# A change to a kernel

A Trainium2 kernel in Tile. Each change is traced through the code before it is run; then its result is given, and at the end why.

## The inputs

From the reference program:

~~~python
D_MODEL = 1024
BATCH = 1
SEQ = 256
DEPTH = 1
D_MIX = D_MODEL
D_CONV = D_MIX // 2
CONV_GROUPS = 8
D_GLA = D_MIX - D_CONV
GLA_HEADS = 4
HEAD_V = D_GLA // GLA_HEADS
HEAD_K = HEAD_V // 2
D_GLA_K = GLA_HEADS * HEAD_K
GATE_RANK = 16
GATE_NORMALIZER = 16.0
CHUNK = 64
D_FF = 2816
CONV_WIDTH = 3
EPS = 1e-6
SPLIT_SIZES = (D_CONV, D_CONV, D_CONV,
               D_GLA_K, D_GLA_K, D_GLA, D_GLA,
               GATE_RANK, GATE_RANK)
D_IN = sum(SPLIT_SIZES)
DEPTH_2 = 2
HEAD_DIM = 64
N_HEADS_TOTAL = D_MODEL // HEAD_DIM
N_HEADS_FOX = N_HEADS_TOTAL // 2
N_HEADS_SB = N_HEADS_TOTAL - N_HEADS_FOX
N_HEADS_SWA = N_HEADS_TOTAL
N_KV_SWA = max(1, N_HEADS_SWA // 8)
WINDOW = 128
Q_BLOCK = 128
ROPE_THETA = 500000.0
ROPE_DIM = HEAD_DIM // 4
D_FF_2 = ((8 * D_MODEL // 3 + 127) // 128) * 128
N_EXPERTS = 8
TOP_K = 2
D_FF_EXPERT = 7 * D_MODEL // 2
D_PLE = 256
LN_EPS = 1e-5
N_EVEN = (DEPTH_2 + 1) // 2
N_ODD = DEPTH_2 // 2
DEEPNORM_ALPHA = (2.0 * DEPTH_2) ** 0.25
def setup_inputs(seed=0):
    out = dict(first_inputs(seed))
    for name, value in second_inputs(seed + 1).items():
        if name != "x":
            out[name + "_2"] = value
    return out
def setup_inputs(seed=0):
    import zlib
    import numpy as np
    out = dict(_drawn_inputs(seed))
    spreads = {}
    factors = {'gate_bias_fwd': 3.655, 'gate_bias_bwd': 3.135, 'c_sinks_2': 7.821, 'router_b_2': 6.476}
    for name, (base, spread) in spreads.items():
        noise = np.random.default_rng([zlib.crc32(name.encode()), seed]).standard_normal(out[name].shape)
        drawn = base * np.exp(spread * noise) if base else spread * noise
        out[name] = jnp.asarray(drawn.astype(out[name].dtype))
    for name, factor in factors.items():
        out[name] = (out[name] * factor).astype(out[name].dtype)
    return out
~~~

## The kernel

This version passes the check below. Parts that the changes do not touch are left out, as marked.

~~~python
from contextlib import ExitStack
import numpy as np
import concourse.bass as bass
import concourse.tile as tile
from concourse import mybir
from concourse._compat import with_exitstack
F32 = mybir.dt.float32
F32R = mybir.dt.float32r
I32 = mybir.dt.int32
AF = mybir.ActivationFunctionType
ALU = mybir.AluOpType
AX = mybir.AxisListType
PSUM = bass.MemoryType.PSUM
P = 128
T = 256
D = 1024
NB = D // P
NFF = 2816 // P
NE = 8
# ... lines 20 to 24 left out
GW = 2048
# ... lines 26 to 28 left out
def lanes():
# ... lines 30 to 33 left out
    for n in range(len(many) + LAG + 1):
# ... lines 35 to 38 left out
        steps += [(what, *b) for what, b in step if b is not None]
# ... lines 40 to 56 left out
for _p, _l in (
# ... lines 58 to 61 left out
    ("moe", (("iota", 128), ("before", 64), ("at_place", 64), ("index", 64))),
# ... lines 63 to 70 left out
def _const_arrays():
# ... lines 72 to 84 left out
    put("index", np.tile(np.arange(8), 8)[None, :])
# ... lines 86 to 142 left out
def _pack_inputs(x):
# ... lines 144 to 169 left out
    moe_gu = a["moe_w_gate_up_2"][0].reshape(NE, 4, 2, P, 2, 7, 2, 256)
    moe_gu = cu(moe_gu.transpose(0, 5, 1, 3, 2, 6, 4, 7)).reshape(NE * 28, P, GW)
# ... lines 172 to 175 left out
    return {
# ... lines 177 to 196 left out
        "moe_gu": moe_gu, "moe_dn": moe_dn,
    }
@with_exitstack
def block_kernel(ctx: ExitStack, tc: tile.TileContext, A: dict, out: bass.AP):
    nc = tc.nc
    V, S, TE = nc.vector, nc.scalar, nc.tensor
    RAW, MORE, LATE, HALVES, AHEAD = 5, 9, 1, 4, 3
    fix = ctx.enter_context(tc.tile_pool(name="fix", bufs=1))
    rawp = ctx.enter_context(tc.tile_pool(name="raw", bufs=RAW))
    hlp = ctx.enter_context(tc.tile_pool(name="hl", bufs=HALVES))
    st = ctx.enter_context(tc.tile_pool(name="st", bufs=2))
    gbctx = tc.tile_pool(name="gb", bufs=1, side="right")
    gbp = gbctx.__enter__()
    tctx = tc.tile_pool(name="tmp", bufs=3, side="right")
    tmp = tctx.__enter__()
    mmp = ctx.enter_context(tc.tile_pool(name="mmp", bufs=4, space=PSUM))
# ... lines 213 to 219 left out
    yctx = tc.tile_pool(name="yp", bufs=1, side="right")
# ... lines 221 to 243 left out
    def SM(name, k=None):
        a, b = SMALL.at[name]
        src, o = (small1, 0) if b <= cut else (small2, cut)
        return src[:, a - o:b - o] if k is None else src[:, a - o + k:a - o + k + 1]
# ... lines 248 to 252 left out
    queue = [("w_in", g) for g in range(12)] + [("w_out", g) for g in (0, 2, 1, 3)]
    queue += [("w_up", g) for g in range(22)] + [("w_down", g) for g in range(12)]
    queue += [("ab_in", g) for g in range(12)] + [("ab_out", g) for g in (0, 2, 1, 3)]
    queue += [("ffn_gu", g) for g in range(22)] + [("ffn_dn", g) for g in range(12)]
    queue += [("ple_p", 0)] + [("ple_g", g) for g in range(4)]
    queue += [("c_qkv", g) for g in range(5)] + [("c_out", g) for g in (0, 2, 1, 3)]
    N_OF = dict(moe_gu=28, moe_dn=14)
    def expert_granules(what, e, j, static=False):
        key, n = dict(up=("moe_gu", 4), down=("moe_dn", 2))[what]
        return [(key, (e, n * j + g) if e and not static else e * N_OF[key] + n * j + g) for g in range(n)]
    moe_queue = [g for step in lanes() for g in expert_granules(*step)]
    queue += moe_queue[:6] + [("rep", 6)] + moe_queue[6:-12] + [("rep", 8), ("ple_p", 1)] + moe_queue[-12:]
    rooms = [("room", 0), ("room", 1), ("room_r", 0), ("room_r", 1)]
    queue += rooms + [("ple_g", g) for g in range(4, 8)]
    rest_queue = []
    for half in range(2):
        blocks = [(e, j) for e in range(4 * half, 4 * half + 4) for j in range(7)]
        for up, down in zip(blocks + [None], [None] + blocks):
            for what, block in (("up", up), ("down", down)):
                if block is not None:
# ... lines 273 to 275 left out
    class Stream:
        def __init__(self, queue, pool, depth):
            self.q, self.at, self.raws, self.used = queue, 0, [], {}
            self.halves = []
            for i, kg in enumerate(queue):
                if kg[0] not in ("rep", "room", "room_r"):
                    self.halves += [(i, 0)] if kg in short else [(i, 0), (i, 1)]
            self.first = {}
            for n, (i, h) in enumerate(self.halves):
                self.first.setdefault(i, n)
            self.parts, self.whole = [], 0
            self.live, self.finished = 0, set()
            self.as_is = {i for i, (key, g) in enumerate(queue) if isinstance(g, tuple) and g[0] % 2}
            self.hold = len(queue)
            self.early = [i for i, kg in enumerate(queue) if kg == ("ple_p", 1)]
            self.taken = set(self.early)
            self.pools = [(pool, depth)]
            self.turn = None
            self.cap = len(queue)
            self.stop = len(self.halves)
            self.fine = set()
        def pool_of(self, i):
            if self.turn is None or i < self.turn:
                return 0
            i = (i - self.turn) % (RAW + MORE + LATE)
            return 1 if i < MORE else 0 if i < MORE + RAW else 2
        def load(self):
            while len(self.raws) < self.cap:
# ... lines 304 to 321 left out
        def other(self, item):
            self.load()
            return self.raws[self.q.index(item)]
        def finish(self, i):
            self.finished.add(i)
            j = self.whole
            while j < len(self.q):
# ... lines 329 to 334 left out
        def split(self, upto):
            while len(self.parts) < min(upto, self.stop):
                n = len(self.parts)
                i, h = self.halves[n]
# ... lines 339 to 353 left out
                if n + 1 == len(self.halves) or self.halves[n + 1][0] != i:
                    self.finish(i)
                self.load()
        def split_early(self):
            self.split(self.first[self.early[0]] + 2)
        def take(self, key):
            while self.q[self.at][0] in ("rep", "room", "room_r") or self.at in self.taken:
# ... lines 361 to 363 left out
            assert self.q[self.at][0] == key, (self.q[self.at], key)
            self.at += 1
            return Granule(self, self.at - 1)
    class Granule:
        def __init__(self, stream, i):
            self.s, self.i, self.n = stream, i, stream.first[i]
        def get(self, h):
            self.s.split(self.n + h + 1 + AHEAD)
            if self.i in self.s.as_is:
                self.s.load()
                return self.s.raws[self.i][:, h * GW // 2:(h + 1) * GW // 2]
            return self.s.parts[self.n + h]
        def free(self, h):
            if self.i not in self.s.as_is:
                self.s.live -= 1
            elif h == 1:
                self.s.finish(self.i)
    expert_at = {}
    ordered = [False]
    def keep(ins):
        return tc.keep_in_program_order(ins) if ordered[0] else ins
    main = Stream(queue, rawp, RAW)
    main.fine |= {0, 1}
# ... lines 387 to 394 stand in the diff
        def __init__(self, h, l):
            self.h, self.l = h, l
    class Split:
        def __init__(self, pool, n, name, tag=None):
            if isinstance(tag, tuple):
                self.h, self.l = (pool.tile([P, n, T], F32R, name=name, tag=t) for t in tag)
                return
            if tag is not None:
                both = pool.tile([P, n, 2, T], F32R, name=name, tag=tag)
                self.h, self.l = both[:, :, 0], both[:, :, 1]
                return
            self.h = pool.tile([P, n, T], F32R, name=name + "_h")
            self.l = pool.tile([P, n, T], F32R, name=name + "_l")
        def put(self, k, src, n=1, parts=slice(0, P)):
            dst_h, dst_l = self.h[parts, k:k + n], self.l[parts, k:k + n]
            S.activation(dst_h, src, AF.Copy)
            V.tensor_tensor(dst_l, src, dst_h, op=ALU.subtract)
    put_off = []
    def flush():
        while put_off:
            todo, put_off[:] = list(put_off), []
            for f in todo:
                f()
    def flush_once():
        todo, put_off[:] = list(put_off), []
        for f in todo:
            f()
    def proj(key, kb, a, evac, n=512):
        nm = n // P
        banks = [mmp.tile([P, 2, T], F32, name="mm") for _ in range((nm + 1) // 2)]
        step = GW // n
        for k0 in range(0, kb, step):
            yield from _part(granule(key), banks, a, k0, min(step, kb - k0), kb, n, evac)
    def _part(g, banks, a, k0, nk, kb, n, evac):
        nm = n // P
        per = GW // 2 // n
        for half in range(0, nk, per):
            hi, lo = g.get(half // per)
            for m in range(nm):
                for k in range(half, min(nk, half + per)):
                    c = (k - half) * n + m * P
                    mm3(banks[m // 2][:, m % 2], hi[:, c:c + P], lo[:, c:c + P],
# ... lines 437 to 441 left out
                if m % 2 == 1 or m == nm - 1:
                    flush_once()
                    if k0 + half + per >= kb:
                        evac(m // 2, banks[m // 2])
                    yield
    def _tok(gs, a, kb, evac):
        for tt in range(2):
            ts_ = slice(tt * P, tt * P + P)
            for g, banks, k0, nk, u in gs:
                for half in range(0, nk, 2):
                    hi, lo = g.get(half // 2)
                    for k in range(half, half + 2):
                        w = slice((k - half) * 512, (k - half) * 512 + 512)
                        mm3(banks[tt], a.h[:, k0 + k, ts_], a.l[:, k0 + k, ts_], hi[:, w], lo[:, w],
# ... lines 456 to 458 left out
                    flush_once()
                    if k0 + half + 2 == kb:
                        evac(u, tt, banks[tt])
                    yield
    def proj_tok(key, kb, a, evac, u=0, pair=None):
        banks = [mmp.tile([P, 512], F32, name="mm") for _ in range(2)]
        n = (kb + 3) // 4
        i = 0
        while i < n:
            gs = []
            for q in range(i, min(n, i + (2 if i == pair else 1))):
                gs.append((granule(key), banks, 4 * q, min(4, kb - 4 * q), u))
            yield from _tok(gs, a, kb, evac)
            i += len(gs)
    def proj_cross(key, a, evac):
        banks = [None, None]
        for u in range(2):
            banks[u] = [mmp.tile([P, 512], F32, name="mm") for _ in range(2)]
            yield from _tok([(granule(key), banks[u], 0, 4, u)], a, NB, evac)
        yield from _tok([(granule(key), banks[u], 4, 4, u) for u in range(2)], a, NB, evac)
    def run(*gens):
        for g in gens:
            for _ in g:
                pass
    class Fill:
        def __init__(self, *gens):
            self.gens = list(gens)
        def step(self, n=1):
            while n and self.gens:
                try:
                    next(self.gens[0])
# ... lines 490 to 492 left out
        def drain(self):
            run(*self.gens)
# ... lines 495 to 499 left out
    def table(func):
# ... lines 501 to 504 left out
        for ins in latest:
            tc.add_manual_dep(load.ins, ins.ins.name, mybir.DependencyInfo(
                mybir.DependencyClass.NoSync, mybir.DependencyReason.DATA), reason="table")
        latest[:] = [load]
    def rsqrt(v, n, which, name, scale=1.0, while_=None):
        y = st.tile([P, n], F32, name=name + "_y")
        keep(V.tensor_scalar(y, v, scale, (EPS, LN_EPS)[which], op0=ALU.mult, op1=ALU.add))
        nc.gpsimd.tensor_tensor(y, y, minus_half[:, :n], op=ALU.pow)
        if while_ is not None:
# ... lines 514 to 540 left out
    def turn_in(tt, then, halves=(0, 1)):
        for h in halves:
            def turn(h=h):
                ps = atp.tile([P, 4, P], F32, name="xT", tag="at")
                for i in range(4):
                    TE.transpose(ps[:, i], X[:, tt, (4 * h + i) * P:(4 * h + i + 1) * P], ident)
                then(h, ps)
            put_off.append(turn)
# ... lines 549 to 554 left out
    def split_in(a, tt, halves=(0, 1)):
        turn_in(tt, split_half(a, tt), halves)
    class PreNorm:
# ... lines 558 to 577 left out
        def factor(self, pool, v, scale, between=None):
            r = rsqrt(v, 2, 0, "rms", scale)
            if between is not None:
# ... lines 581 to 612 left out
    V.tensor_tensor(wlr_l, wlr, wlr_h, op=ALU.subtract)
    main.cap = 2
    main.load()
    nc.sync.dma_start(X, A["x"].rearrange("t p d -> p t d"))
    main.cap = len(queue)
    main.load()
# ... lines 619 to 626 left out
    with tc.tile_pool(name="gla", bufs=1, side="right") as gp, tc.tile_pool(name="gla2", bufs=2, side="right") as gp2:
# ... lines 628 to 662 left out
        for k in range(NB):
            mm3(plr[:32, :T], wlr_h[:, k * 32:k * 32 + 32], wlr_l[:, k * 32:k * 32 + 32],
# ... lines 665 to 667 left out
        for tt in range(2):
# ... lines 669 to 672 left out
        V.tensor_tensor(R2, R, R, op=ALU.mult)
# ... lines 674 to 677 left out
        for tt in range(2):
# ... lines 679 to 757 left out
        def head_out(h, sm_):
# ... lines 759 to 763 left out
            for d in range(2):
                for c in range(4):
                    s = state[d][c]
                    if s is None:
# ... lines 768 to 773 left out
            put_off.append(lambda: so.add(h, q[:, 0], C("inv_e")))
        prev = None
        for h in range(4):
            sm_ = scores(h)
            F.step(1)
            if prev is not None:
# ... lines 780 to 788 left out
    with tc.tile_pool(name="mo", bufs=1, side="right") as mo:
# ... lines 790 to 805 left out
    hctx = tc.tile_pool(name="hid", bufs=1, side="right")
    hid = hctx.__enter__()
    h_ = Split(hid, NFF, "hid")
    with tc.tile_pool(name="cgv", bufs=2, side="right") as cgp:
# ... lines 810 to 823 left out
        first = [mmp.tile([P, 512], F32, name="mm") for _ in range(2)]
        u0 = hid.tile([P, 2, 512], F32, name="u0")
        def evac_first(u, tt, ps):
# ... lines 827 to 830 left out
            if tt == 1:
# ... lines 832 to 839 left out
                put_off.append(back)
        r_R = []
        conv_evac_0 = conv_evac(0)
        for tt in range(2):
            pn.square(tt)
        run(proj_tok("w_up", NB, a, evac_first, pair=0))
        R = r_R[0][1]
        for j in range(1, 11):
# ... lines 848 to 851 left out
            run(proj("w_up", NB, a, evac))
    a = Split(inp, NB, "a")
    with tc.tile_pool(name="mo", bufs=1, side="right") as mo:
        evac = post_rms(1, mo, "y", lambda tt: split_in(a, tt))
        for u in range(2):
            run(proj_tok("w_down", NFF, h_, evac, u, pair=4 if u else None))
    hctx.__exit__(None, None, None)
    tctx.__exit__(None, None, None)
    class LayerNorm:
        def __init__(self, row, then, func, gb=gb, src=None):
            self.src = src
            if row is not None:
# ... lines 864 to 870 left out
        def sums(self, u, tt):
            src = X if self.src is None else self.src
# ... lines 873 to 880 left out
                ordered[0] = (tt == 0)
        def mean(self, tt):
            mv = st.tile([P, 2], F32, name="ln_mv")
            keep(V.bn_aggr(mv, self.st[:, tt]))
            return rsqrt(mv[:, 1:2], 1, 1, "ln", while_=lambda: self.centre(tt, mv))
        def centre(self, tt, mv):
            for u in range(2):
                cs = slice(u * 512, u * 512 + 512)
                src = X if self.src is None else self.src
                keep(V.scalar_tensor_tensor(X[:, tt, cs], src[:, tt, cs], mv[:, 0:1], self.gb[:, 0, cs],
                                            op0=ALU.subtract, op1=ALU.mult))
        def scale(self, tt, r):
            for u in range(2):
                cs = slice(u * 512, u * 512 + 512)
                keep(V.scalar_tensor_tensor(X[:, tt, cs], X[:, tt, cs], r, self.gb[:, 1, cs],
                                            op0=ALU.mult, op1=ALU.add))
# ... lines 897 to 903 stand in the diff
                hi, lo = g.get(k)
                for u in range(2):
                    w = slice(u * 512, u * 512 + 512)
# ... lines 907 to 918 stand in the diff
                t = self.pool.tile([P, 512], F32, name="sg", tag="sg", bufs=2)
                step = 512 // pieces if (u, tt) == (1, 1) else 512
                for c in range(0, 512, step):
                    w, cs = slice(c, c + step), slice(u * 512 + c, u * 512 + c + step)
                    act(t[:, w], ps[:, w], AF.Sigmoid)
                    V.tensor_tensor(t[:, w], t[:, w], self.pp[:, tt, cs], op=ALU.mult)
                    V.tensor_tensor(X[:, tt, cs], X[:, tt, cs], t[:, w], op=ALU.add)
                    then(u, tt, cs)
            for u in range(2):
                yield from proj_tok("ple_g", NB, a, evac, u, pair=0)
    def pipelined(n, first, second, third, fill):
        held = {}
        for i in range(n + 1):
            if i < n:
                held[i] = first(i)
# ... lines 934 to 943 left out
    yctx = tc.tile_pool(name="yp", bufs=1, side="right")
    yp = yctx.__enter__()
    o_ = Split(yp, NB, "y2")
    with tc.tile_pool(name="att", bufs=1, side="right") as ap_, tc.tile_pool(name="att2", bufs=3, side="right") as aw:
# ... lines 948 to 966 left out
        run(proj_tok("ab_in", NB, a, to_tok(vt), pair=0))
        run(proj("ab_in", NB, a, to(qT, 0.125)))
# ... lines 969 to 972 left out
        V.tensor_tensor(wfa_l, wfa, wfa_h, op=ALU.subtract)
        pf = bank()
        for k in range(NB):
            mm3(pf[:8, :T], wfa_h[:, k * 8:k * 8 + 8], wfa_l[:, k * 8:k * 8 + 8], a.h[:, k], a.l[:, k],
# ... lines 977 to 985 left out
        V.tensor_tensor(lfT, lfT, ft, op=ALU.subtract)
# ... lines 987 to 990 left out
        for tt in range(2):
# ... lines 992 to 1012 left out
        def softmax_rows(ss, extra=None, mx=None):
            sm = aw.tile([P, 2], F32, name="sm")
            if mx is None:
# ... lines 1016 to 1019 left out
            if extra is None:
# ... lines 1021 to 1026 left out
            if extra is not None:
# ... lines 1028 to 1138 left out
    hctx = tc.tile_pool(name="hid", bufs=1, side="right")
    hid = hctx.__enter__()
    h_ = Split(hid, NFF, "hid")
    with tc.tile_pool(name="cgv", bufs=2, side="right") as cgp:
        u0 = hid.tile([P, 2, T], F32, name="u0")
        def evac_first(u, tt, ps):
            act(u0[:, tt], ps[:, 0:T], AF.Silu)
            V.tensor_tensor(u0[:, tt], u0[:, tt], ps[:, T:], op=ALU.mult)
            if tt == 1:
# ... lines 1148 to 1153 left out
                put_off.append(back)
        run(proj_tok("ffn_gu", NB, a, evac_first, pair=0))
        for j in range(1, 11):
# ... lines 1157 to 1163 left out
            run(proj("ffn_gu", NB, a, evac))
    with tc.tile_pool(name="ple", bufs=1) as pl:
# ... lines 1166 to 1169 left out
        ple = Ple(pl, pts, pl.tile([P, 2, D], F32, name="pp"))
        a = Split(inp, NB, "a")
        ln = LayerNorm(4, lambda tt: split_in(a, tt), AF.Sigmoid)
        for u in range(2):
            run(proj_tok("ffn_dn", NFF, h_, ln.evac, u, pair=4 if u else None))
        hctx.__exit__(None, None, None)
        gbctx.__exit__(None, None, None)
        hctx = tc.tile_pool(name="hid2", bufs=1, side="right")
        hid2 = hctx.__enter__()
        run(ple.side())
        a2 = Split(hid2, NB, "a2")
        run(ple.gate(a, lambda u, tt, cs: split_in(a2, tt, (u,))))
# ... lines 1182 to 1185 left out
    main.pools += [(rawx, MORE), (None, 0)]
    main.turn = len(main.raws)
    main.hold = queue.index(("rep", 6))
# ... lines 1189 to 1193 left out
    cnt, cap, perm = fix.tile([P, 8], F32, name="cnt"), fix.tile([P, 8], F32, name="cap"), fix.tile([P, 8, 8], F32, name="perm")
    cnti = fix.tile([P, 1], I32, name="cnti")
# ... lines 1196 to 1200 left out
    with tc.tile_pool(name="swa", bufs=1, side="right") as ap_, tc.tile_pool(name="swa2", bufs=3, side="right") as aw:
# ... lines 1202 to 1217 left out
        def evac_kv(j, ps):
            S.activation(kT[:, 0], ps[:, 0], AF.Copy)
            S.activation(vT, ps[:, 1], AF.Copy)
            def more():
# ... lines 1222 to 1230 left out
                put_off.append(swap)
            put_off.append(more)
        def evac_q(u):
            def evac(j, ps):
                dst = qT[:, 4 * u + 2 * j:4 * u + 2 * j + 2]
                S.activation(dst, ps, AF.Copy, scale=0.125)
                put_off.append(lambda: rope(dst, 2))
            return evac
        run(proj("c_qkv", NB, a, evac_kv, n=256))
        run(proj("c_qkv", NB, a, evac_q(0)))
# ... lines 1241 to 1269 left out
        def router():
# ... lines 1271 to 1282 left out
            put_off.append(sums)
        router()
        class RoutedNorm(LayerNorm):
            def sums(self, u, tt):
# ... lines 1287 to 1289 left out
                def then(h, ps):
# ... lines 1291 to 1293 left out
                    put_off.append(lambda: self.logits(tt, h))
                turn_in(tt, then, (u,))
                if u == 1:
                    mv = st.tile([P, 2], F32, name="ln_mv")
                    V.bn_aggr(mv, self.st[:, tt])
                    r = rsqrt(mv[:, 1:2], 1, 1, "ln")
                    if tt == 1:
                        table(self.func)
                    self.mr[tt] = mv, r
                    put_off.append(lambda: self.norm(tt, mv, r))
            def norm(self, tt, mv, r):
                m = st.tile([P, 1], F32, name="ln_m")
                V.scalar_tensor_tensor(m, mv[:, 0:1], -1.0, r, op0=ALU.mult, op1=ALU.mult)
                for u in range(2):
                    cs = slice(u * 512, u * 512 + 512)
                    S.activation(X[:, tt, cs], X[:, tt, cs], AF.Identity, scale=r, bias=m)
            def logits(self, tt, h):
                for k in range(4 * h, 4 * h + 4):
# ... lines 1312 to 1317 stand in the diff
                V.scalar_tensor_tensor(l, rg, mv[:, 0:1], lp[:, 0:8], op0=ALU.mult, op1=ALU.add)
                V.scalar_tensor_tensor(l, l, r, rb, op0=ALU.mult, op1=ALU.add)
                ge = st.tile([P, 8, 8], F32, name="rt_ge", bufs=1)
                gt = st.tile([P, 8, 8], F32, name="rt_gt", bufs=1)
                other, own = l.unsqueeze(1).to_broadcast([P, 8, 8]), l.unsqueeze(2).to_broadcast([P, 8, 8])
                V.tensor_tensor(ge, other, own, op=ALU.is_ge)
                V.tensor_tensor(gt, other, own, op=ALU.is_gt)
                V.tensor_tensor(ge, ge, C("before").rearrange("p (a b) -> p a b", a=8), op=ALU.mult)
                V.tensor_tensor(gt, gt, ge, op=ALU.max)
# ... lines 1327 to 1334 stand in the diff
        def new_slots():
            return st.tile([P, 2, P], F32, name="oh", bufs=1)
        def ranks(tt):
            pk = mmp.tile([P, 512], F32, name="mm")
            if tt == 0:
                TE.matmul(pk[:, 0:8], strib, selb[:, 0], start=True, stop=True)
            else:
                TE.matmul(pk[:, 0:8], onesb, selb[:, 0], start=True, stop=False)
                TE.matmul(pk[:, 0:8], strib, selb[:, 1], start=False, stop=False)
                TE.matmul(pk[:, 8:16], onesb, selb[:, 0], start=False, stop=False)
                TE.matmul(pk[:, 8:16], onesb, selb[:, 1], start=False, stop=True)
            V.tensor_copy(rank[:, tt], pk[:, 0:8])
            if tt == 0:
                first_oh.append(new_slots())
            slots(first_oh[0], tt)
            if tt == 1:
                V.tensor_copy(cnt, pk[:, 8:16])
        ln = RoutedNorm(None, None, AF.Exp)
        ln.lp, ln.mr = {}, {}
# ... lines 1354 to 1359 stand in the diff
                F.step(1)
                if count[0] == 10:
                    flush()
            elif count[0] > 22 and count[0] <= 30:
                F2.step(1)
        pipelined(8, swa_scores, turned, swa_values, fill)
        F2.drain()
        flush()
    hctx.__exit__(None, None, None)
    main.pools[2] = (ctx.enter_context(tc.tile_pool(name="rawy", bufs=LATE)), LATE)
    with tc.tile_pool(name="moe", bufs=1, side="right") as mp, tc.tile_pool(name="moe2", bufs=2, side="right") as mw, \
            tc.tile_pool(name="moeh", bufs=2, side="right") as mh:
        Y = mp.tile([P, 2, D], F32, name="Y")
        def gates():
            oh1, oh2, t8 = (mp.tile([P, 2, 8], F32, name=n) for n in ("oh1", "oh2", "t8"))
            m1, m2, ga = (mp.tile([P, 2, 1], F32, name=n) for n in ("m1", "m2", "ga"))
            for oh, m, n in ((oh1, m1, 0.0), (oh2, m2, 1.0)):
                tc.keep_in_program_order(V.tensor_scalar(oh, place, n, None, op0=ALU.is_equal))
                V.tensor_tensor(t8, oh, lg, op=ALU.mult)
                V.tensor_reduce(m, t8, axis=AX.X, op=ALU.add)
            V.tensor_tensor(m2, m2, m1, op=ALU.subtract)
            tc.keep_in_program_order(act(m2, m2, AF.Exp))
            table(AF.Silu)
            V.tensor_scalar(ga, m2, 1.0, None, op0=ALU.add)
            V.reciprocal(ga, ga)
            V.tensor_tensor(m2, m2, ga, op=ALU.mult)
# ... lines 1386 to 1392 stand in the diff
                tt, op = n // 2, (ALU.mult, ALU.add)[n % 2]
                tc.keep_in_program_order(V.tensor_tensor(X[:, tt], X[:, tt], gain[:, n % 2], op=op))
                if n < 3:
                    put_off.append(lambda: gains(n + 1))
# ... lines 1397 to 1408 stand in the diff
            V.tensor_tensor(le, other, own, op=ALU.is_le)
            V.tensor_tensor(le, le, by8("before"), op=ALU.mult)
            V.tensor_tensor(lt, lt, le, op=ALU.max)
            V.tensor_reduce(pos, lt, axis=AX.X, op=ALU.add)
            V.tensor_tensor(perm, pos.unsqueeze(1).to_broadcast([P, 8, 8]), by8("at_place"), op=ALU.is_equal)
            V.tensor_tensor(le, perm, by8("index"), op=ALU.mult)
            V.tensor_reduce(t8, le, axis=AX.X, op=ALU.add)
# ... lines 1416 to 1421 stand in the diff
            V.tensor_reduce(pos[:, 0:1], t8, axis=AX.X, op=ALU.max)
            V.tensor_scalar(pos[:, 0:1], pos[:, 0:1], 0.0, None, op0=ALU.max)
            V.tensor_copy(cnti, pos[:, 0:1])
            tc.keep_in_program_order(V.tensor_scalar(slot, sel8, -1000.0, 1000.0, op0=ALU.mult, op1=ALU.add))
            V.tensor_tensor(slot, slot, rank, op=ALU.add)
            in_order(slot_w, slot)
        def in_order(dst, src):
            t = st.tile([P, 8, 8], F32, name="rt_ge", bufs=1)
            for tt in range(2):
                V.tensor_tensor(t, perm, src[:, tt].unsqueeze(1).to_broadcast([P, 8, 8]), op=ALU.mult)
                V.tensor_reduce(dst[:, tt], t, axis=AX.X, op=ALU.add)
        touched = []
        def slots_of(dst, rk, e, tt, scale=None):
            V.tensor_scalar(dst, C("iota")[:, :dst.shape[-1]], rk[:, tt, e:e + 1], scale,
                            op0=ALU.is_equal, op1=ALU.bypass if scale is None else ALU.mult)
        def gather_few(rk, e):
            xg = mp.tile([P, NB, FEW], F32, name="xgf")
# ... lines 1439 to 1442 left out
            for k in range(NB):
                for tt in range(2):
                    TE.matmul(ps[:, k], X[:, tt, k * P:k * P + P], oh[:, tt],
                              start=(k == 0 and tt == 0), stop=(k == NB - 1 and tt == 1))
            S.activation(xg, ps, AF.Copy)
            yield xg, oh
        def gather(rk, e, wait=None):
            xg = mp.tile([P, NB, 2, P], F32R, name="xg", tag="xg")
            def products(ps, b, tt):
                for i in range(4):
                    k = 4 * b + i
                    TE.matmul(ps[:, i], X[:, tt, k * P:k * P + P], oh[:, tt],
                              start=(tt == 0 and i == 0), stop=(tt == 1 and i == 3))
            def room():
                return mmp.tile([P, 4, P], F32, name="xgp", tag="mm")
# ... lines 1458 to 1466 stand in the diff
                    slots_of(oh[:, tt], rk, e, tt)
            for b in range(2):
                ks = slice(4 * b, 4 * b + 4)
                if wait is None:
                    ps = room()
                    products(ps, b, 0)
                    products(ps, b, 1)
                else:
                    products(banks[b], b, 1)
                    ps = mw.tile([P, 4, P], F32, name="v", tag="sg")
                    for i in range(4):
                        g, c = SM("ln_r_g", 4 * b + i), SM("ln_r_b", 4 * b + i)
                        if i % 2:
                            V.tensor_scalar(ps[:, i], banks[b][:, i], g, c, op0=ALU.mult, op1=ALU.add)
                        else:
                            S.activation(ps[:, i], banks[b][:, i], AF.Identity, scale=g, bias=c)
# ... lines 1483 to 1485 left out
        def add_up(u, tt, ps, first):
            cs = slice(u * 512, u * 512 + 512)
            if first:
# ... lines 1489 to 1491 left out
        class ExpertOfFew:
# ... lines 1493 to 1496 left out
            def gates(self):
# ... lines 1498 to 1500 left out
                def turn():
                    pt = bank()
                    for tt in range(2):
                        for s in range(2):
                            TE.matmul(pt[rows_of(s), tt * P:tt * P + P], oh[:, tt], ident,
                                      start=(tt == 0), stop=(tt == 1), skip_group_check=True)
                    S.activation(self.gT, pt[:, :T], AF.Copy)
                    put_off.append(slot_gates)
# ... lines 1509 to 1515 left out
                put_off.append(turn)
            def up(self, j, before=iter(()), soon=False):
                ps = mmp.tile([P, 512], F32, name="mm")
                for q in range(4):
                    if q == 2:
                        run(before)
                    g = granule("moe_gu")
# ... lines 1523 to 1528 left out
                    flush_once()
                    next(before, None)
                sg = mw.tile([P, T], F32, name="sgf")
                def gated():
                    tc.keep_in_program_order(act(sg, ps[:, 0:T], AF.Silu))
                    tc.keep_in_program_order(V.tensor_tensor(sg, sg, ps[:, T:], op=ALU.mult))
                    put_off.append(turn)
                def turn():
                    pt = bank()
                    for m in range(2):
                        tc.keep_in_program_order(TE.transpose(pt[:, m * P:m * P + P], sg[:, m * P:m * P + P], ident))
                    ht = mh.tile([P, 2, P], F32, name="ht")
                    V.tensor_copy(ht, pt[:, :T].rearrange("p (a b) -> p a b", a=2))
                    self.hts.append(ht)
                if soon:
                    gated()
                else:
                    put_off.append(gated)
            def down(self, j, after=iter(())):
                if self.py is None:
                    self.py = bank()
                for t in range(2):
# ... lines 1551 to 1558 left out
                    flush_once()
                    next(after, None)
            def finish(self, last=None):
# ... lines 1562 to 1564 left out
                def scatter(tt):
                    ps = [bank() for _ in range(2)]
                    for n, y in enumerate((yh, yl)):
                        for u in range(2):
                            TE.matmul(ps[u], self.gT[rows_of(u), tt * P:tt * P + P], y[rows_of(u)],
                                      start=(n == 0), stop=(n == 1))
                    for u in range(2):
                        add_up(u, tt, ps[u], False)
                        if last is not None:
                            last(u, tt)
                def both():
                    for tt in range(2):
                        scatter(tt)
                def one(tt):
                    scatter(tt)
                    if tt == 0:
                        put_off.append(lambda: one(1))
                put_off.append(both if last is not None else lambda: one(0))
        class Expert:
# ... lines 1584 to 1588 left out
            def gates(self):
                e, gt_ = self.e, self.oh
                def turn():
                    pt = bank()
                    for tt in range(2):
                        TE.transpose(pt[:, tt * P:tt * P + P], gt_[:, tt], ident)
                    S.activation(self.gT, pt[:, :T], AF.Copy)
                    put_off.append(slot_gates)
# ... lines 1597 to 1601 left out
                put_off.append(turn)
            def up(self, j, before=iter(()), soon=False):
# ... lines 1604 to 1607 left out
                for q in range(4):
                    if q == 2:
                        run(before)
                    g = granule("moe_gu")
                    for half in range(2):
                        (hi, lo), k = g.get(half), 2 * q + half
                        for gu, ps in enumerate((pg, pu)):
                            mm3(ps.rearrange("p (t c) -> p t c", t=2), self.xg[:, k, 0], self.xg[:, k, 1],
                                columns(hi, gu), columns(lo, gu), start=(k == 0), stop=(k == NB - 1))
                        g.free(half)
                    flush_once()
                    next(before, None)
                sg = mw.tile([P, 512], F32, name="sg")
                def gated():
                    tc.keep_in_program_order(act(sg, pg, AF.Silu))
                    tc.keep_in_program_order(V.tensor_tensor(sg, sg, pu, op=ALU.mult))
                    put_off.append(turn)
                def turn():
                    pt = bank()
                    for q in range(4):
                        TE.transpose(pt[:, q * P:q * P + P], sg[:, q * P:q * P + P], ident)
                    if soon:
                        split(pt)
                    else:
                        put_off.append(lambda: split(pt))
# ... lines 1633 to 1641 left out
                else:
                    put_off.append(gated)
            def down(self, j, after=iter(())):
                if not self.py:
                    self.py = [bank(), bank()]
                for q in range(2):
                    g = granule("moe_dn")
                    for half in range(2):
# ... lines 1650 to 1652 left out
                        for n in range(2):
                            w = slice(n * 512, n * 512 + 512)
                            mm3(self.py[n], hh[:, kk], hl[:, kk], hi[:, w], lo[:, w],
                                start=(j == 0 and kk == 0), stop=(j == 6 and kk == 3))
                        g.free(half)
                    flush_once()
                    next(after, None)
            def finish(self, last=None):
                ys = []
                for n in range(2):
                    yh, yl = ((mh if n else mw).tile([P, 512], F32R, name="y", tag=t)
                              for t in (("hh", "hl") if n else ("sg", "sg")))
                    S.activation(yh, self.py[n], AF.Copy, scale=self.gs)
                    V.scalar_tensor_tensor(yl, self.py[n], self.gs, yh, op0=ALU.mult, op1=ALU.subtract)
                    ys.append((yh, yl))
                def scatter(u, tt):
                    ps = bank()
                    for n, y in enumerate(ys[u]):
                        TE.matmul(ps, self.gT[:, tt * P:tt * P + P], y, start=(n == 0), stop=(n == 1))
                    add_up(u, tt, ps, not touched)
                def all_at_once():
                    for tt in range(2):
# ... lines 1675 to 1684 stand in the diff
        def experts(rk, cb, half, end=None):
            coming = gather(rk, 4 * half)
            before = None
            for e in range(4 * half, 4 * half + 4):
                if before is None:
                    got = [next(coming)]
                ex = Expert(e, *got[0], rk, cb)
                ex.up(0, coming)
                if before is not None:
                    before.down(6)
                    before.finish()
                ex.gates()
                if e % 4 == 3 and end is not None:
                    end.load()
                for j in range(1, 7):
                    ex.up(j, soon=(j == 6 and e % 4 == 3))
                    if j == 6 and e % 4 < 3:
                        coming = gather(rk, e + 1)
                        got = []
                        ex.down(5, (got.append(next(coming)) for _ in range(1)))
# ... lines 1705 to 1707 left out
            before.down(6, iter(()) if end is None else end.split_p())
            before.finish(None if end is None else end.norm().sums)
        def all_experts(wait, end):
            steps = lanes()
            now, coming, got, wanted = {}, {}, {}, []
            def inputs(e):
                coming[e] = (gather_few if e % 2 else gather)(slot_w, e)
                got[e] = next(coming[e])
                yield
            coming[0] = gather(slot_w, 0, wait)
            got[0] = next(coming[0])
            run(coming[0])
            for n, (what, e, j) in enumerate(steps):
                if what == "up":
                    if j == 0:
                        now[e] = (ExpertOfFew if e % 2 else Expert)(e, *got[e], slot_w, comb_w)
                    now[e].up(j, coming[e], soon=(e, j) == (7, 6))
                    if j == (0 if e else 1):
                        now[e].gates()
                    if e == 7 and j == 0:
                        end.load()
                    if j == 6 and e < 6:
                        wanted.append(e + 2)
                    if e == 0 and j == LAG - 1:
                        wanted.append(1)
                    continue
                after = inputs(wanted.pop(0)) if e % 2 == 0 and wanted else iter(())
                if (e, j) == (7, 6):
                    now[e].down(j, end.split_p())
                    now[e].finish(end.norm().sums)
                    continue
                now[e].down(j, after)
                if j == 6:
                    now[e].finish()
                if (e, j) == (6, 6):
                    main.split_early()
        class End:
            def load(self):
                self.pt = mw.tile([P, 2, T], F32, name="pt", bufs=1)
                tc.keep_in_program_order(nc.gpsimd.dma_start(self.pt, A["pt"][1]))
                self.a = None
            def room(self, item):
                return stream[0].other(item).rearrange("p (n d) -> p n d", n=2)
            def split_p(self):
                pts = Split(mp, 2, "pts", "xg")
                self.ple = Ple(mw, pts, self.room(("room", 0)))
                yield
                pts.put(0, self.pt, 2)
                yield
            def norm(self):
                nonlocal X
                def split(tt):
                    if self.a is None:
                        self.a = Parts(*(stream[0].other(("room_r", n)).rearrange("p (k t) -> p k t", k=NB) for n in range(2)))
                    split_in(self.a, tt)
                X = self.room(("room", 1))
                return LayerNorm(None, split, AF.Sigmoid, self.room(("rep", 8)), src=Y)
# ... lines 1765 to 1777 stand in the diff
        with tc.If(most > 0):
            X = X_moe
            latest[:] = []
            table(AF.Silu)
            stream[0] = Stream(rest_queue, *main.pools[0])
            stream[0].pools, stream[0].turn = main.pools, 0
            for tt in range(2):
                V.tensor_tensor(R8["slot2"][:, tt], slot[:, tt], cap, op=ALU.subtract)
            end = End()
            experts(R8["slot2"], comb, 0)
            flush()
            experts(R8["slot2"], comb, 1, end)
            end.rest()
            flush()
def kernel(**inputs):
    import concourse.bacc as _bacc
    import concourse.tile as _tile
    from concourse.bass_utils import run_bass_kernel_spmd as _run
# ... lines 1796 to 1808 left out
~~~

## The check

Each version is built for the chip and then run in the instruction-level simulator with its race detector on. The run must end, and the outputs must be finite and agree with the reference within bounds. A version can fail by a data race, a semaphore race, a deadlock, NaN or inf, wrong values, a read of memory that it has not written, or a refusal by the build. The simulator fills memory that was never written with NaN and refuses most reads of bytes that still belong to an earlier tile. Tile gives a tile its slot at its first write; tiles of one tag take their slots in the order in which the code first writes them, while other ready work may be reordered; a deadlock over slots is found when the kernel is built.

## Change 1, to the kernel above

~~~diff
--- before.py
+++ after.py
@@ -387,8 +387,10 @@
     stream = [main]
     def granule(key):
         return stream[0].take(key)
-    def mm3(o, lh, ll, rh, rl, start, stop):
-        TE.matmul(o, lh, rl, start=start, stop=False)
+    def mm3(o, lh, ll, rh, rl, start, stop, pin=False):
+        ins = TE.matmul(o, lh, rl, start=start, stop=False)
+        if pin:
+            tc.keep_in_program_order(ins)
         TE.matmul(o, lh, rh, start=False, stop=False)
         TE.matmul(o, ll, rh, start=False, stop=stop)
     class Parts:
@@ -897,7 +899,7 @@
     class Ple:
         def __init__(self, pool, p, pp):
             self.pool, self.p, self.pp = pool, p, pp
-        def side(self):
+        def side(self, alone=False):
             g = granule("ple_p")
             banks = [[mmp.tile([P, 512], F32, name="mm") for _ in range(2)] for _ in range(2)]
             for k in range(2):
@@ -907,12 +909,13 @@
                     for tt in range(2):
                         ts_ = slice(tt * P, tt * P + P)
                         mm3(banks[u][tt], self.p.h[:, k, ts_], self.p.l[:, k, ts_], hi[:, w], lo[:, w],
-                            start=(k == 0), stop=(k == 1))
+                            start=(k == 0), stop=(k == 1), pin=alone)
                         if k == 1:
                             S.activation(self.pp[:, tt, w], banks[u][tt], AF.Copy)
                     if u == 1:
                         g.free(k)
-                    flush_once()
+                    if not alone:
+                        flush_once()
                     yield
         def gate(self, a, then, pieces=1):
             def evac(u, tt, ps):
@@ -1312,6 +1315,8 @@
                     TE.matmul(self.lp[tt][:, 0:8], xT[0][:, k, tt * P:tt * P + P], wrg[:, k * 8:k * 8 + 8],
                               start=(k == 0), stop=(k == NB - 1))
                 if h == 1:
+                    if tt == 1:
+                        ranks(0)
                     put_off.append(lambda: self.route(tt, *self.mr[tt], self.lp[tt]))
             def route(self, tt, mv, r, lp):
                 l = lg[:, tt]
@@ -1327,8 +1332,6 @@
                 V.tensor_reduce(place[:, tt], gt, axis=AX.X, op=ALU.add)
                 V.tensor_scalar(selb[:, tt], place[:, tt], 1.5, None, op0=ALU.is_lt)
                 V.tensor_scalar(sel8[:, tt], place[:, tt], 1.5, None, op0=ALU.is_lt)
-                if tt == 0:
-                    put_off.append(lambda: ranks(0))
         first_oh = []
         def slots(oh, tt):
             V.tensor_scalar(oh[:, tt], C("iota"), rank[:, tt, 0:1], sel8[:, tt, 0:1], op0=ALU.is_equal, op1=ALU.mult)
@@ -1354,6 +1357,7 @@
         F = Fill(proj("c_qkv", NB, a, evac_q(1)))
         count = [0]
         F2 = Fill(proj_cross("c_out", o_, ln.evac))
+        main.stop = main.first[queue.index(("moe_gu", 0))] + 2
         def fill():
             count[0] += 1
             if count[0] <= 10:
@@ -1386,7 +1390,7 @@
             V.tensor_tensor(oh1, oh1, ga.to_broadcast([P, 2, 8]), op=ALU.mult)
             V.tensor_tensor(oh2, oh2, m2.to_broadcast([P, 2, 8]), op=ALU.mult)
             V.tensor_tensor(comb, oh1, oh2, op=ALU.add)
-            sort()
+            leftover()
             in_order(comb_w, comb)
             gain = main.other(("rep", 6)).rearrange("p (n d) -> p n d", n=2)
             def gains(n):
@@ -1397,12 +1401,13 @@
                 else:
                     main.hold = len(queue)
             put_off.append(lambda: gains(0))
+        pos, t8b = mp.tile([P, 8], F32, name="pos"), mp.tile([P, 8], F32, name="t8b")
         def sort():
-            pos, t8 = mp.tile([P, 8], F32, name="pos"), mp.tile([P, 8], F32, name="t8b")
+            t8 = t8b
             lt, le = (st.tile([P, 8, 8], F32, name=n, bufs=1) for n in ("rt_ge", "rt_gt"))
             def by8(v):
                 return C(v).rearrange("p (a b) -> p a b", a=8)
-            tc.keep_in_program_order(V.tensor_copy(t8, cnt))
+            V.tensor_copy(t8, cnt)
             V.memset(t8[:, 0:1], 1000.0)
             other, own = t8.unsqueeze(1).to_broadcast([P, 8, 8]), t8.unsqueeze(2).to_broadcast([P, 8, 8])
             V.tensor_tensor(lt, other, own, op=ALU.is_lt)
@@ -1416,6 +1421,8 @@
             V.tensor_copy(who, t8)
             for e in range(1, 8):
                 expert_at[e] = nc.values_load(who[0:1, e:e + 1], engines=(mybir.EngineType.SP,), min_val=0, max_val=7)
+        def leftover():
+            t8 = t8b
             V.tensor_scalar(cap, pos, 3.5, float(P - FEW), op0=ALU.is_gt, op1=ALU.mult)
             V.tensor_scalar(cap, cap, float(FEW), None, op0=ALU.add)
             V.tensor_tensor(t8, cnt, cap, op=ALU.subtract)
@@ -1458,9 +1465,9 @@
             if wait is not None:
                 oh = first_oh[0]
                 banks = [room() for _ in range(2)]
-                for b in range(2):
-                    products(banks[b], b, 0)
+                products(banks[0], 0, 0)
                 wait()
+                products(banks[1], 1, 0)
             else:
                 oh = new_slots()
                 for tt in range(2):
@@ -1675,10 +1682,11 @@
                         for u in range(2):
                             scatter(u, tt)
                             last(u, tt)
-                def one(n):
-                    scatter(n // 2, n % 2)
-                    if n < 3:
-                        put_off.append(lambda: one(n + 1))
+                def one(tt):
+                    for u in range(2):
+                        scatter(u, tt)
+                    if tt == 0:
+                        put_off.append(lambda: one(1))
                     else:
                         touched.append(self.e)
                 put_off.append(all_at_once if last is not None else lambda: one(0))
@@ -1765,13 +1773,20 @@
             def rest(self):
                 def out_part(u, tt, cs):
                     nc.sync.dma_start(out[tt, :, cs], X[:, tt, cs])
-                run(self.ple.side())
+                side = self.ple.side(True)
+                next(side)
+                flush_once()
+                run(side)
                 while self.a is None:
                     flush_once()
                 run(self.ple.gate(self.a, out_part, 2))
         put_off.append(gates)
         X_moe, end = X, End()
-        all_experts(lambda: ranks(1), end)
+        def wait():
+            ranks(1)
+            sort()
+            main.stop = len(main.halves)
+        all_experts(wait, end)
         most = nc.values_load(cnti[0:1, 0:1], min_val=0, max_val=T)
         end.rest()
         flush()
~~~

### Trace

1. The diff, hunk by hunk.
 - `mm3` gains `pin`, which keeps the first of its three matmuls in program order.
 - `Ple.side` gains `alone`: its `mm3` calls are pinned and its four `flush_once()` calls are skipped. It touches four "mm" banks and `pp`.
 - `logits`: `ranks(0)` is now called at (tt=1, h=1). `route` no longer puts it off. This touches an "mm" bank, `rank` and `first_oh`.
 - `main.stop` is capped at two halves past the start of `("moe_gu", 0)`.
 - `sort` is divided into `sort` and `leftover`. `pos` and `t8b` move out of the function, and one order pin goes.
 - `gather`: the second bank's tt=0 products come after `wait()`.
 - `Expert.finish`: `one` runs per tt instead of per (u, tt).
 - `End.rest`: one `next(side)`, one `flush_once()`, then the rest of `side` with no flush. The new `wait` runs `ranks(1)` and `sort()` and lifts the stop.

2. `mm3` keeps its operands, flags and banks. Only the order of instructions can change, and every default caller has `pin=False`. Legality is unaffected.

3. Does `ranks(0)` still follow `route(0)`, which writes `selb[:, 0]` and `sel8[:, 0]`? `proj_cross` evacuates (u,tt) as (0,0), (1,0), (0,1), (1,1).
 - Taking `sums` as directly called, the turn for (tt 0, h 1) runs in the flush after evac (1,0). `logits(0,1)` runs one flush later and puts off `route(0)`, which runs in the next flush.
 - The turn for (tt 1, h 1) is queued only at evac (1,1), and `logits(1,1)` comes two flushes after that.
 - `put_off` is first in, first out, so `route(0)` is traced first. `selb`, `sel8` and `place` for tt=0 are written before they are read.
 - `pk` takes an "mm" bank after all four `proj_cross` banks have had their evac, so no slot cycle shows.

4. Does `main.stop` starve a reader? `AHEAD = 3` would allow three halves of `moe_gu` to be split by the last `c_out` get; the cap allows two. The next `get` that needs more is in `up(0)`. `gather(slot_w, 0, wait)` calls `wait()` before that, and `main.stop = len(main.halves)` lifts the cap. So `self.s.parts[self.n + h]` exists by the time it is indexed. The body of `load` is left out; this only delays one half.

5. `sort` before `gates`:
 - It reads `cnt`, which `ranks(1)` writes immediately before.
 - `perm`, `who` and `expert_at` are written earlier than before, so `in_order` finds `perm` ready.
 - `leftover` reads `pos` for `cap`, then overwrites `pos[:, 0:1]`. It overwrites `t8b` after the copy to `who`, and Tile tracks that write after read.
 - `lt` and `le` are "rt_ge" and "rt_gt" with one buffer; their last reads are in `sort`, and `in_order` takes "rt_ge" later.
 - `pos` and `t8b` are bound before `all_experts` runs, so the closures resolve.
 - `values_load` on SP now comes earlier, but its inputs depend on nothing issued after it.

6. `gather` first-writes "mm" tiles in the order `banks[0]`, `pk`, `banks[1]`, with four slots. `products(banks[1], 1, 0)` starts its group with `start=(tt == 0 and i == 0)`, and the tt=1 products follow. X is not yet changed by `gains`, which is put off. It reads `first_oh[0][:, 0]` while `slots(..., 1)` writes the other column. This is safe by tracked dependences.

7. `Expert.finish`. Old order (u,tt): 00, 01, 10, 11 over four flushes. New order: 00, 10 in one flush and 01, 11 in the next. The u=0 `yh`/`yl` pair on tag "sg" had its last read in the second flush before and still does. The "hh"/"hl" pair is released two flushes sooner. `touched` is appended after tt=1, so all four scatters of expert 0 see `not touched` as true. No fault there.

8. `End.rest`: who writes `self.a`, and when?
 - `all_experts` ends with `now[e].finish(end.norm().sums)` for (7,6), an `ExpertOfFew`. That does `put_off.append(both ...)`.
 - `self.a` is None. It is set only inside `split(tt)`, which calls `split_in(self.a, tt)`.
 - `split_in` calls `turn_in`, and `turn_in` only does `put_off.append(turn)`. The transposes and the `then(h, ps)` that fills `a.h` and `a.l` run when `turn` is flushed.
 - `flush_once` copies the list and empties it first, so anything queued during a flush waits for the next flush.

9. Run it in the old version, where `side` flushes four times. Flush 1 runs `both`, with `sums` for each (u,tt). If `sums` calls its continuation directly, `self.a` is set there and four turns are queued. Flush 2 runs the turns, and flushes 3 and 4 leave room for any put-off half. Then `gate` starts with data. The body of `sums` is left out, so the exact flush that sets `self.a` is not visible; the old count leaves up to three flushes after `both`.

10. Run it in the new version.
 - `next(side)` does k=0, u=0 and does not flush. `flush_once()` runs `both`. `run(side)` does the other three steps; `if not alone:` skips every flush.
 - Case one: `self.a` was set in that one flush. Then `while self.a is None` does not run at all, and the turns are still in `put_off`.
 - Case two: `self.a` is still None. The loop flushes until `split` sets it and stops right after that flush, again with the turn still queued.

11. Could anything flush between that point and the first read? `run(self.ple.gate(self.a, out_part, 2))` enters `proj_tok("ple_g", ..., pair=0)` and then `_tok`. For tt=0, k0=0, half=0 it runs `hi, lo = g.get(half // 2)`, which splits and loads weights. Then it runs `mm3(banks[tt], a.h[:, k0 + k, ts_], ...)` for k=0 and 1. `flush_once()` stands after those. `take` only steps over queue items, as far as printed. So six matmuls read `a.h[:, 0:2, 0:128]` and `a.l` of the same range before the turn that writes them is traced.

12. What lies in those bytes? `self.a` is `Parts` over the tiles `("room_r", 0)` and `("room_r", 1)`, weight-slot tiles reserved as rooms. The printed code writes them only through `split_half`. With no earlier write the tile has no slot or content of its own, so the read meets unwritten bytes or bytes of an earlier weight tile. Dependences cannot repair it, because the writer comes later in the code. The second `end.rest()` inside `tc.If` repeats the pattern.

13. Weighing: steps 2 to 7 close. Step 11 is certain on every schedule unless a left-out line of `LayerNorm.sums` flushes on its own. The forecast is a read of memory not yet written, at the first `ple_g` product of the last gate. NaN would be its second face.

Verdict before the run: it reads memory that it has not written, or goes out of bounds (chance of passing: 12 in 100).

### Result

The version read memory that it had not written, or went out of bounds.

~~~text
RuntimeError: Attempt to read data for sbuf tensor raw_13638 (id: 2201) accessed memory that's potentially conflicting with
  - raw_13403 (line 312, id: 2152)
~~~

## Trying a fix

Steps 10 to 12 found it. The message's raw_13638 (id 2201) fits a `room_r` tile read through `self.a` before its turn is traced; its bytes still belong to raw_13403 (id 2152, line 312). The turns need flushing before `gate`, in the one `rest` that both ends share.

~~~diff
--- before.py
+++ after.py
@@ -1778,6 +1778,5 @@
                 flush_once()
                 run(side)
-                while self.a is None:
-                    flush_once()
+                flush()
                 run(self.ple.gate(self.a, out_part, 2))
         put_off.append(gates)
~~~

`flush()` repeats until `put_off` is empty, so `self.a` is set and every turn, with any put-off half, is traced before `gate` reads it. `side` still runs without inner flushes. The `room_r` tiles are now first written after all `side` work, so weights loaded meanwhile could disturb slot order, and a fault hidden in the earlier hunks is possible. Both seem modest risks, since printed dependences otherwise close. Chance of passing: 82 in 100.

The patched version passed the check.

The pass confirms that tracing the queued turns before `gate` removes this fault; the patched version was not run on a chip. It is a cure: `flush()` empties `put_off` in both cases of step 10. That `self.a` is then set rests on the left-out body of `sums`. It gives up leaving the tt=1 turns for `_tok`'s first flush, but `side` keeps its pins and skipped flushes. Both ends share `rest`, so no other place needs mending. No hunk was tested alone.

## Why change 1 failed

The rule, from the code: put-off writers must be traced before their reader. A test that `self.a` exists says nothing of its contents, and Tile's tracked dependences order a read only after writers traced before it.

In the earlier kernel the four flushes inside `side` protected these lines: the first ran `both`, and three were left for the turns. A chip would be harmed: by the code the products would use stale bytes (not run).

The trace in hindsight. Step 11 decided it: two k values of three matmuls each, six reads, stand before `flush_once()` in `_tok`, while step 8 had shown that `turn_in` only queues. Steps 9 and 10 left open which flush sets `self.a`, since the body of `sums` is left out; both cases end with the turns queued, and the runs do not tell them apart. Step 11 also rested on left-out lines of `take`, and step 13 on `sums` not flushing by itself; the message and the pass of the patched version agree with both. Step 12's account of the bytes matches the message, though the pair's roles stay likely.

To carry over. When a change removes flushes of a put-off queue, count the flushes left between queuing each writer and its first reader; a loop that tests whether the object exists does not show that its contents were written.
